# A change to a kernel

A Trainium2 kernel in raw Bass. Each change is traced through the code before it is run; then its result is given, and at the end why.

## The inputs

From the reference program:

~~~python
D_MODEL = 1024
BATCH = 1
SEQ = 512
DEPTH = 1
DEC_BATCH = 8
DEC_SEQ = 1
PAST_LEN = 4096
PAGE_SIZE = 128
N_META = 16
MLA_HEADS = 8
Q_LORA = 384
KV_LORA = 256
NOPE_DIM = 64
ROPE_DIM = 32
V_DIM = 64
ROPE_THETA = 10000.0
Q_BLOCK = 128
RET_HEADS = 4
RET_DK = 128
RET_DV = 128
RET_CHUNK = 128
D_FF = 2816
CONV_W = 3
LN_EPS = 1e-5
RMS_EPS = 1e-6
ALPHA = (2 * DEPTH) ** 0.25
BETA = (8 * DEPTH) ** -0.25
IN_SIZES = (Q_LORA, KV_LORA, ROPE_DIM, RET_HEADS * RET_DK, RET_HEADS * RET_DK, RET_HEADS * RET_DV, RET_HEADS * RET_DV, D_MODEL, D_MODEL)
N_IN = Q_LORA + KV_LORA + ROPE_DIM + 2 * RET_HEADS * RET_DK + 2 * RET_HEADS * RET_DV + 2 * D_MODEL
kernel_name = 'mla_retention_convffn_hybrid_step'
~~~

The reference program's inputs, by name, type and shape:

~~~text
x_prompt: float32 [1, 512, 1024]
x_sample: float32 [8, 1, 1024]
cache_kv_latent: float32 [1, 320, 128, 256]
cache_k_rope: float32 [1, 320, 128, 32]
state_retention: float32 [1, 8, 4, 128, 128]
state_ffn_conv: float32 [1, 8, 2, 2816]
page_table: int32 [8, 32]
meta_tokens: float32 [16, 1024]
ln0_g: float32 [1024]
ln0_b: float32 [1024]
w_in: float32 [1, 1024, 4768]
q_norm_g: float32 [1, 384]
kv_norm_g: float32 [1, 256]
w_uq: float32 [1, 384, 8, 96]
w_uk: float32 [1, 256, 8, 64]
w_uv: float32 [1, 256, 8, 64]
ret_gn_g: float32 [1, 512]
w_attn_out: float32 [1, 512, 1024]
w_ret_out: float32 [1, 512, 1024]
w_o: float32 [1, 1024, 1024]
ln1_g: float32 [1, 1024]
ln1_b: float32 [1, 1024]
w_ffn_in: float32 [1, 1024, 5632]
conv_w: float32 [1, 3, 2816]
conv_b: float32 [1, 2816]
w_ffn_out: float32 [1, 2816, 1024]
ln2_g: float32 [1, 1024]
ln2_b: float32 [1, 1024]
~~~

## The kernel

This version passes the check below. Parts that the changes do not touch are left out, as marked.

~~~python
from contextlib import ExitStack, contextmanager
import numpy as np
import concourse.bass as bass
from concourse import mybir
ALU = mybir.AluOpType
ACT = mybir.ActivationFunctionType
F32 = mybir.dt.float32
F32R = mybir.dt.float32r
I32 = mybir.dt.int32
AX = mybir.AxisListType.X
P = 128
D = 1024
KT = D // P
SEQ, META, DEC = 512, 16, 8
COLS = DEC + META + SEQ
HALF = COLS // 2
T0 = DEC + META
NT = 5
HEADS, NOPE, ROPE, VD = 8, 64, 32, 64
QD_ = NOPE + ROPE
QL, KVL = 384, 256
RH, RD = 4, 128
DFF = 2816
FT = DFF // P
PAGE, NPAGES = 128, 32
PAST = PAGE * NPAGES
NCH = 8
# ... lines 28 to 31 left out
OFF_Q, OFF_C, OFF_KR, OFF_RQ = 0, 384, 640, 672
OFF_RK, OFF_RV, OFF_RG = 1184, 1696, 2208
OFF_GA, OFF_GB = 2720, 3744
# ... lines 35 to 38 left out
def shape_constants():
# ... lines 40 to 64 left out
    sq[:, 0] = np.eye(P)
    sq[:, 1] = 1.0
    sq[:, 2] = 1.0 / P
# ... lines 68 to 74 stand in the diff
    m[:, 24] = i % 4
    m[:, 25] = 8 * (i % 4)
    for g in range(4):
        for j in range(HEADS):
            m[32 * g + j, 26 + HEADS * g + j] = 1.0
        for h in range(HEADS):
# ... lines 81 to 86 stand in the diff
    def __init__(self, sem, step=1, start=0):
        self.sem, self.step, self.n, self.term, self.inside = sem, step, start, 0, False
    def add(self, k=1):
        assert not k or not Count.looping or self.inside, f"not declared in the loop: {self.sem}"
        self.n += k
    def after(self, k=1):
        self.add(k)
        assert self.n > 0, f"a wait against zero: {self.sem}"
        return self.term + self.n * self.step
    looping = False
@contextmanager
def loop(eng, count, per):
    with eng.Fori(0, count) as i:
        begun = {}
        for c, k in per.items():
            begun[c], c.term, c.inside = c.n, i * (k * c.step), True
        Count.looping = True
        yield i
        Count.looping = False
        bad = {str(c.sem): (c.n - begun[c], k) for c, k in per.items() if c.n - begun[c] != k}
        assert not bad, f"counts per iteration differ (found, declared): {bad}"
    for c, k in per.items():
        c.n += (count - 1) * k
        c.term, c.inside = 0, False
def build(nc, ins, outs):
    ctx = ExitStack()
    with ctx:
# ... lines 114 to 120 left out
        def fixed(name, shape, dt=F32):
            n = int(np.prod(shape[1:])) * 4
            t = nc.alloc_sbuf_tensor_at(name, shape, dt, offset=base + top[0])
            top[0] += -(-n // 32) * 32
            return t
        XH = fixed("x_hi", [P, KT, COLS], F32R)
        XL = fixed("x_lo", [P, KT, COLS], F32R)
        RAW = fixed("w_raw", [P, 2, 8, SLOT_W])
        WH = fixed("w_hi", [P, 2, 8, SLOT_W], F32R)
        WL = fixed("w_lo", [P, 2, 8, SLOT_W], F32R)
        ab_off = top[0]
        AT = fixed("attn_T", [P, 4, COLS])
# ... lines 133 to 139 stand in the diff
        CSP = fixed("conv_last_T", [P, FT, 2])
        CSS = fixed("conv_new_T", [P, 2, FT, 4])
        QS = fixed("q_sample", [P, HEADS, DEC])
        EPS = fixed("eps", [P, 2])
# ... lines 144 to 148 left out
        PTI = fixed("page_table_rows", [P, DEC], I32)
        IDX = fixed("page_rows", [P, DEC, NCH + 1], I32)
        CN8 = fixed("latent_new_T", [P, 2, DEC])
        KR8 = fixed("rope_new_T", [P, DEC])
# ... lines 153 to 158 left out
        def plan(start, *items):
            got, off = [], start
            for name, shape, *dt in items:
                got.append(at(name, off, shape, *dt))
                off += -(-int(np.prod(shape[1:])) * 4 // 32) * 32
            return got, off
        IDENT, ONES, MEAN, CENTRE, CAUSAL = (SQ[:, j, :] for j in range(5))
        (XK,), e0 = plan(0, ("x_tok", [P, NT, D]))
        e0 = max(e0, 32768)
        (VR, CN, LN0), _ = plan(e0 + 21760, ("vec_rows", [P, 2, P]), ("conv_rows", [16, 2, 1408]), ("ln0_T", [P, 2 * KT]))
        (RR, HC, RQ, RK, RV, RG, SW, TP, RQD, KDEC, VTOK, KTOK0, VBLK, INT, IN0, RS, ST, OT, OC, OSQ,
         ORS), e1 = plan(
            e0, ("ret_rope", [P, 2, COLS]), ("ret_head", [P, RH, 2 * P + T0 + 8]), ("rq", [P, COLS]),
            ("rk", [P, COLS]), ("rv", [P, COLS]), ("rg", [P, COLS]), ("rot_swap", [P, COLS]),
            ("rot_tmp", [P, COLS]), ("rq_dec", [P, 4, P]), ("k_dec", [P, NT, P]), ("v_tok", [P, NT, P]),
            ("k_tok0", [P, P]), ("v_blocks", [P, DEC, P], F32R), ("inner", [P, 4, P]), ("inner0", [P, T0]),
            ("states", [P, NT, P]), ("state_s", [P, DEC, P]), ("o_T", [P, COLS]), ("o_cent", [P, COLS]),
# ... lines 176 to 188 stand in the diff
        assert PGC.shape[2] * KVL * 4 == 32768
        (PGR, SCB, PB, QRB, SSM, OL, SPART, OPART, QNW, QRW, RTT), e4 = plan(
            65536, ("pages_r", [P, 2, NPAGES, ROPE]),
# ... lines 192 to 224 left out
        PS = ctx.enter_context(nc.psum_tensor("PS", [P, 8, 512], F32))
        def pair(p, lo=0, hi=P):
            return PS[lo:hi, 2 * p:2 * p + 2, 0:HALF]
        def two(ap):
            return ap.rearrange("p (a b) -> p a b", a=2)
        def head_space(hh, lo, n, rows=P):
# ... lines 231 to 235 left out
        s_free = [sem(f"psum_free{p}") for p in range(4)]
        s_fa = [sem(f"psum_full_for_act{p}") for p in range(4)]
        s_fd = [sem(f"psum_full_for_dve{p}") for p in range(4)]
        s_act, s_dve, s_pool = sem("act_own_order"), sem("dve_own_order"), sem("pool_own_order")
        s_win = [sem(f"weights_landed{j}") for j in range(2)]
        s_whi, s_wsplit, s_done = sem("weights_hi"), sem("weights_split"), sem("slot_done")
# ... lines 242 to 262 left out
        S = sems
        w_in = ins["w_in"][0].rearrange("(k p) n -> p k n", p=P)
# ... lines 265 to 269 left out
        w_uq = ins["w_uq"][0].rearrange("(k p) h n -> p k h n", p=P)
        w_uk = ins["w_uk"][0].rearrange("(k p) h n -> p k (h n)", p=P)
        w_uv = ins["w_uv"][0].rearrange("(k p) h n -> p k (h n)", p=P)
        N_RET = 0
        N_LAT = N_RET + 2 * RH
        N_GATE = N_LAT + 3
# ... lines 276 to 290 left out
        def evac_cols(t):
            c0, r = tile_cols(t)
            return slice(c0, c0 + r), r
# ... lines 294 to 297 left out
        def _(sp):
            raw_free = Count(S["weights_split"])
            state_stored, sn, inner = Count(S["state_stored"], 16), Count(S["sn_ready"]), Count(S["inner_ready"])
            final_stored = Count(S["final_state_stored"], 16)
            out_stored = Count(S["out_stored"], 16)
# ... lines 303 to 307 left out
            def cols_slot(n, w, c0, c1, nk=8, k0=0, first=False):
                par = buf(n)
                slot(par, [(RAW[:, par, 0:nk, 0:P], w[:, k0:k0 + nk, bass.ds(c0, P)]),
                           (RAW[:, par, 0:nk, P:2 * P], w[:, k0:k0 + nk, bass.ds(c1, P)])], first)
# ... lines 312 to 333 left out
            def state_store(h):
                sp.wait_ge(inner.sem, inner.after())
                sp.dma_start(outs[4][0, 0, bass.ds(h, 1)].rearrange("h k v -> k (h v)"), RS[:, NT - 1, :]
                             ).then_inc(S["final_state_stored"], 16)
                sp.wait_ge(sn.sem, sn.after())
                sp.dma_start(sto_dram[:, :, bass.ds(h, 1), :].rearrange("k b h v -> k b (h v)"), ST[:]
                             ).then_inc(S["state_stored"], 16)
                sp.wait_ge(state_stored.sem, state_stored.after())
            state_load(0)
            sp.wait_ge(S["x_feat"], 5)
            sp.dma_start(xT_scr, XS[:]).then_inc(S["x_tok_stored"], 16)
# ... lines 345 to 351 left out
            cols_slot(N_LAT, w_in, OFF_Q, OFF_Q + P)
            par = (N_LAT + 1) % 2
            slot(par, [(RAW[:, par, :, 0:P], w_in[:, :, OFF_Q + 2 * P:OFF_Q + 3 * P]),
# ... lines 355 to 368 stand in the diff
                    src = w_uq[:, :, bass.ds(p * 2 + hh, 1), :].rearrange("p k h n -> p k (h n)")
                    sp.dma_start(UQ[:, :, hh, 0:QD_], src[:, :, 0:QD_]).then_inc(hw, 16)
                    sp.dma_start(UQ[:, :, hh, QD_:QD_ + 16], src[:, :, QD_ - 16:QD_]).then_inc(hw, 16)
# ... lines 372 to 384 stand in the diff
            store(outs[3][0, 0, 0:META, :], KRO[DEC:T0, 0, :])
# ... lines 386 to 396 stand in the diff
            cols_slot(N_MERGE + 2, w_ao, 0, P, 4)
            cols_slot(N_MERGE + 3, w_ao, 2 * P, 3 * P, 4)
            for j in range(2):
# ... lines 400 to 457 left out
        def _(pool):
# ... lines 459 to 466 left out
                ).then_inc(page_sem(b, c), 16)
            def rope_page(b):
                nc.gpsimd.indirect_dma_start(
# ... lines 470 to 481 stand in the diff
                chunk(1, c)
            def pace(b, c):
                if c >= 2:
# ... lines 485 to 514 left out
        def _(act):
            chain = Count(S["act_own_order"])
            landed = [Count(s_win[j], 16) for j in range(2)]
            reuse = Count(s_done)
            done = Count(s_done)
            fa = [Count(s_fa[p]) for p in range(4)]
            def hi(n, nk=8, first=False):
                par = buf(n)
                act.wait_ge(landed[par].sem, landed[par].after(2))
                if not first:
                    act.wait_ge(reuse.sem, reuse.after())
                nc.scalar.activation(WH[:, par, 0:nk], RAW[:, par, 0:nk], ACT.Copy).then_inc(s_whi, 1)
# ... lines 527 to 544 left out
            def feat(ks, t0, t1):
                cols = slice(tile_cols(t0)[0], sum(tile_cols(t1)))
                for k in ks:
                    src = PS[:, 4 + k // 2, 256 * (k % 2):256 * (k % 2) + 256] if t0 else PS[:, 2, T0 * k:T0 * (k + 1)]
                    last = nc.scalar.activation(XS[:, k, cols], src, ACT.Identity, scale=LN0[:, k:k + 1],
                                                bias=LN0[:, KT + k:KT + k + 1])
# ... lines 551 to 575 left out
            k_feat, q_feat, head_done = Count(S["k_feat"]), Count(S["q_feat"]), Count(S["head_done"])
            def swap(scale):
                for lo in (0, 64):
                    ins_ = nc.scalar.activation(two(SW[lo:lo + 64, :]), pair(0, 64 - lo, 128 - lo), ACT.Copy,
                                                scale=scale)
                ins_.then_inc(S["swap_ready"], 1)
            def centred():
                act.wait_ge(fa[2].sem, fa[2].after())
                nc.scalar.activation(two(OC[:]), pair(2), ACT.Copy)
                nc.scalar.activation(two(OSQ[:]), pair(2), ACT.Square).then_inc(S["sq_ready"], 1)
            def deviation():
                act.wait_ge(fa[3].sem, fa[3].after())
                nc.scalar.activation(two(ORS[:]), pair(3), ACT.Sqrt, bias=EPS[:, 0:1]).then_inc(S["sd_ready"], 1)
            sample_rows = Count(S["sample_rows"])
            def sample_rows_back():
                act.wait_ge(sample_rows.sem, sample_rows.after())
                nc.scalar.activation(SOUT[:], PS[:, 6, 0:P], ACT.Copy).then_inc(S["rows_back"], 1)
            def ret_head(prev, n_next):
# ... lines 594 to 601 left out
                act.wait_ge(done.sem, done.after())
                nc.scalar.activation(two(RV[:]), pair(1), ACT.Copy).then_inc(s_free[1], 1)
# ... lines 604 to 606 left out
                act.wait_ge(fa[0].sem, fa[0].after())
# ... lines 608 to 610 left out
                act.wait_ge(done.sem, done.after())
                if prev:
                    act.wait_ge(head_done.sem, head_done.after())
                nc.scalar.activation(two(RG[:]), pair(1), ACT.Silu).then_inc(S["g_ready"], 1)
            ret_head(False, 2)
# ... lines 616 to 655 stand in the diff
            act.sem_inc(S["gate_stored0"], 16)
            act.sem_inc(S["gate_stored1"], 16)
            def gate(g, p):
                s, m, half = g // 4, (g // 2) % 2, g % 2
                if g % 4 == 3:
                    act.wait_ge(done.sem, done.after())
                else:
                    act.wait_ge(gate_full.sem, gate_full.after())
                if g % 4 == 0:
                    act.wait_ge(stored[s].sem, stored[s].after())
                ins_ = nc.scalar.activation(SG[:, s, m, half * HALF:(half + 1) * HALF], PS[:, half, 0:HALF],
                                            ACT.Tanh, scale=0.5)
                ins_.then_inc(S[f"gate_free{half}"], 1)
# ... lines 669 to 672 left out
            def exps(s):
# ... lines 674 to 676 left out
                at_ = 16 * hh
                nc.scalar.activation(EX[0:r, hh, 0:w], head_space(hh, 0, w, r), ACT.Exp, bias=SMX[0:r, at_:at_ + 1],
                                     accum_out=SMX[0:r, at_ + 4:at_ + 5]).then_inc(S["exp_ready"], 1)
            def probs_back(s):
                t, hh = divmod(s, 2)
                act.wait_ge(probs_turned.sem, probs_turned.after())
# ... lines 683 to 686 left out
                nc.scalar.activation(PTS[0:META, hh, 0, 0:r], head_space(hh, 0, r, META), ACT.Copy
                                     ).then_inc(S["probs_back"], 1)
            def hi_quarter(n, q):
                par, k = buf(n), slice(2 * q, 2 * q + 2)
                if q == 0:
                    act.wait_ge(landed[par].sem, landed[par].after(2))
                    act.wait_ge(reuse.sem, reuse.after())
                last = nc.scalar.activation(WH[:, par, k], RAW[:, par, k], ACT.Copy)
# ... lines 695 to 703 stand in the diff
                gate(2, p)
                for s in range(2 * NT):
                    probs_back(s)
                    if s % 2:
                        gate(3 + s // 2, p)
                    if s and s + 1 < 2 * NT:
# ... lines 710 to 718 stand in the diff
                act.wait_ge(ct.sem, ct.after())
                nc.scalar.activation(CT[:, c].rearrange("p a b -> p (a b)"),
                                     PS[:, 0:2, :].rearrange("p a b -> p (a b)"), ACT.Copy
                                     ).then_inc(S["ct_act"], 1)
            def exp_sample(par):
                act.wait_ge(shifted.sem, shifted.after())
                nc.scalar.activation(PB[:, par, 0:33], SCB[:, par], ACT.Exp, scale=SCALE).then_inc(S["exp_s"], 1)
            def parts_back(a):
                act.wait_ge(scored.sem, scored.after(2))
                nc.scalar.activation(SPART[:, a, :], PS[:, 4 + a, 0:P], ACT.Copy).then_inc(S["parts_back"], 1)
# ... lines 729 to 875 left out
        def _(dve):
# ... lines 877 to 881 left out
            def lo(n, nk=8):
                par = buf(n)
                dve.wait_ge(whi.sem, whi.after())
                V.tensor_tensor(WL[:, par, 0:nk], RAW[:, par, 0:nk], WH[:, par, 0:nk].bitcast(F32), ALU.subtract
                                ).then_inc(s_wsplit, 1)
# ... lines 887 to 1025 left out
                ins_.then_inc(S["inner_ready"], 1)
            V.memset(QBL[:], 0.0)
            ret_head(0, False)
# ... lines 1029 to 1045 stand in the diff
            hd = Count(S["head_done"])
            dve.wait_ge(hd.sem, hd.after(RH))
            R0, R1 = slice(64, 96), slice(96, 128)
            def rotated(p, j):
                dve.wait_ge(chain.sem, chain.after(0))
                V.tensor_tensor(two(TQ[R0, 0, :]), pair(p, 96, 128), two(MR[R1, :]), ALU.mult)
                V.tensor_tensor(two(TQ[R0, 1, :]), pair(p, 64, 96), two(MR[R0, :]), ALU.mult).then_inc(chain.sem, 1)
                dve.wait_ge(chain.sem, chain.after())
            rotated(1, 0)
            for j in range(2):
                V.tensor_tensor(KTB[R0, j, :], TQ[R0, 0, :], TQ[R0, 1, :], ALU.add).then_inc(chain.sem, 1)
                chain.add()
# ... lines 1058 to 1064 stand in the diff
            dve.wait_ge(chain.sem, chain.after())
# ... lines 1066 to 1092 stand in the diff
                t, hh = divmod(s, 2)
                dve.wait_ge(scores.sem, scores.after())
                r, w = tile_cols(t)[1], score_width(t)
# ... lines 1096 to 1104 left out
            def normalise(s):
# ... lines 1106 to 1108 left out
                at_ = 16 * hh
# ... lines 1110 to 1113 left out
            def attn_pair(p):
# ... lines 1115 to 1129 left out
                V.tensor_copy(UKT[0:64].rearrange("p a b c -> p (a b c)"), PS[0:64, 6, :]).then_inc(S["uk_T_ready"], 1)
# ... lines 1131 to 1135 left out
                last.then_inc(s_free[3], 1)
# ... lines 1137 to 1140 left out
                for s in range(2, 2 * NT):
                    maxima(s)
                    normalise(s)
                    if s >= 6:
                        lo_quarter(N_GATE, s - 6)
                dve.wait_ge(fd[1].sem, fd[1].after())
# ... lines 1147 to 1155 stand in the diff
            lat_turned = Count(S["lat_turned"])
            def stage_query(b):
                par = b % 2
# ... lines 1159 to 1230 left out
            attn_done = Count(S["attn_done"], start=1)
# ... lines 1232 to 1485 left out
        def _(pe):
# ... lines 1487 to 1489 left out
            def tile(par, m, nk, xh, xl, k0, p, done=None, start=True, stop=True, halves=(0, 1), ks=None):
                for k in ks or range(nk):
                    for w, xs in ((WH, (xh, xl)), (WL, (xh,))):
                        for j, x in enumerate(xs):
                            for half in halves:
                                bank = 2 * p + half
                                last = T.matmul(PS[:, bank, 0:HALF], w[:, par, k, m * P:(m + 1) * P],
                                                x[:, k0 + k, half * HALF:(half + 1) * HALF],
                                                start=start and k == 0 and w is WH and j == 0,
                                                stop=stop and k == nk - 1 and w is WL)
                if done is not None:
                    last.then_inc(done, 1)
            def small(p, lhs, rhs, done):
                for half in range(2):
                    for i, (a, b) in enumerate(zip(lhs, rhs)):
                        last = T.matmul(PS[:, 2 * p + half, 0:HALF], a, b[:, half * HALF:(half + 1) * HALF],
                                        start=i == 0, stop=i == len(lhs) - 1)
                last.then_inc(done, 1)
# ... lines 1508 to 1552 left out
            def outputs():
                pe.wait_ge(inner.sem, inner.after())
                for t in range(1, NT):
                    out = PS[:, 6, P * (t - 1):P * t]
                    T.matmul(out, VTOK[:, t, :], INT[:, t - 1, :], start=True, stop=False)
                    T.matmul(out, RS[:, t - 1, :], RQD[:, t - 1, :], start=False, stop=True)
                T.matmul(PS[:, 7, 0:T0], VTOK[0:T0, 0, :], IN0[0:T0, :], start=True, stop=True).then_inc(s_fd[3], 1)
                for j in range(2):
                    last = T.matmul(PS[:, 4 + j, :], KS[0:96, :],
                                    VBLK[0:96, 4 * j:4 * j + 4, :].rearrange("p b v -> p (b v)"), start=True, stop=True)
                last.then_inc(s_fd[2], 1)
            def sample_out():
                pe.wait_ge(sn.sem, sn.after())
                for b in range(DEC):
                    rows_ = slice(32 * (b % 4), 32 * (b % 4) + 32)
                    last = T.matmul(PS[rows_, 6, 0:P], QBL[:, b, :], ST[:, b, :], start=b < 4, stop=b >= 4,
                                    skip_group_check=True)
                last.then_inc(S["sample_rows"], 1)
            rows_back = Count(S["rows_back"])
            def sample_sum():
                pe.wait_ge(rows_back.sem, rows_back.after())
                T.matmul(PS[:, 7, 32:32 + DEC], SOUT[:], SMALL[:, 58:58 + DEC], start=True, stop=True).then_inc(s_fd[3], 1)
            def centre():
                pe.wait_ge(ot.sem, ot.after())
                small(2, [CENTRE], [OT], s_fa[2])
            def variance():
                pe.wait_ge(sq.sem, sq.after())
                small(3, [MEAN], [OSQ], s_fa[3])
            def ret_head(prev):
# ... lines 1582 to 1606 left out
                for t in range(1, NT):
                    c, _ = evac_cols(t)
# ... lines 1609 to 1619 left out
                last.then_inc(s_fd[3], 1)
# ... lines 1621 to 1623 left out
                for t in range(1, NT):
                    c, _ = evac_cols(t)
                    T.matmul(PS[:, 4, P * (t - 1):P * t], RK[:, c], RQ[:, c], start=True, stop=True)
                    last = T.matmul(PS[:, 5, P * (t - 1):P * t], KDEC[:, t, :], VTOK[:, t, :], start=True, stop=True)
                last.then_inc(s_fd[2], 1)
                T.matmul(PS[0:T0, 6, 0:T0], RK[:, 0:T0], RQ[:, 0:T0], start=True, stop=True)
                T.matmul(PS[:, 6, P:2 * P], KDEC[0:T0, 0, :], VTOK[0:T0, 0, :], start=True, stop=True
                         ).then_inc(s_fd[3], 1)
            ret_head(False)
# ... lines 1633 to 1683 stand in the diff
                    if g % 4 == 0:
                        pe.wait_ge(split.sem, split.after())
                    pe.wait_ge(gate_free[half].sem, gate_free[half].after())
# ... lines 1687 to 1693 left out
                if 7 in k_range:
                    last.then_inc(s_done if g % 4 == 3 else S["gate_full"], 1)
            def scores(s):
# ... lines 1697 to 1706 left out
            def turn_probs(s):
# ... lines 1708 to 1715 left out
                last.then_inc(S["probs_turned"], 1)
            def weigh(t):
                r = tile_cols(t)[1]
                for k in range(t + 1):
                    w = P if k else META
                    for hh in range(2):
                        rows_ = slice(64 * hh, 64 * hh + 64)
                        out = PS[rows_, 2, P * (t - 1):P * t] if t else PS[rows_, 3, 0:T0]
# ... lines 1724 to 1738 stand in the diff
                    c, r = evac_cols(t)
                    if t == 0:
                        c, r = slice(DEC, T0), META
# ... lines 1742 to 1744 left out
                last.then_inc(s_fd[2], 1)
                for hh in range(2):
                    for k in range(2):
# ... lines 1748 to 1754 stand in the diff
                    for hh in range(2):
                        last = T.matmul(PS[:, 6, (2 * k + hh) * DEC:(2 * k + hh + 1) * DEC], UKT[0:NOPE, hh, k, :],
                                        QT[0:NOPE, hh, 0:DEC], start=True, stop=True)
                last.then_inc(s_fd[3], 1)
                gate(2, range(4))
                pe.wait_ge(free[2].sem, free[2].after())
                pe.wait_ge(free[3].sem, free[3].after())
# ... lines 1762 to 1764 left out
                for s in range(2 * NT):
                    turn_probs(s)
                    gate(3 + s // 2, range(4 * (s % 2), 4 * (s % 2) + 4))
                    pe.wait_ge(probs_back.sem, probs_back.after())
                    if s + 2 < 2 * NT:
                        scores(s + 2)
# ... lines 1771 to 1784 stand in the diff
            pe.wait_ge(gate_free[0].sem, gate_free[0].after())
            pe.wait_ge(gate_free[1].sem, gate_free[1].after())
# ... lines 1787 to 2117 left out
def kernel(**inputs):
# ... lines 2119 to 2124 left out
    for name in _INS:
        a = _np.ascontiguousarray(inputs[name])
        arrays[f"in_{name}_dram"] = a
        ins[name] = nc.dram_tensor(f"in_{name}_dram", a.shape, _mybir.dt.from_np(a.dtype), kind="ExternalInput").ap()
# ... lines 2129 to 2133 left out
~~~

## The check

Each version is built for the chip and then run in the instruction-level simulator with its race detector on. The run must end, and the outputs must be finite and agree with the reference within bounds. A version can fail by a data race, a semaphore race, a deadlock, NaN or inf, wrong values, a read of memory that it has not written, or a refusal by the build. The simulator fills memory that was never written with NaN and refuses most reads of bytes that still belong to an earlier tile. The race detector takes semaphore waits and drains, with what follows from them, as order. Queue order serves between TensorE's matmuls and transposes, except in the row-tile case below; on another engine it does not order a compute instruction's write after an earlier compute instruction's read, whatever the distance. It also counts as data races, when nothing orders them, two engines on one PSUM bank and 32-partition quadrant, reads included; two matmuls from different row tiles of one tiling mode into one bank and quadrant; and two Pool instructions in which different Q7 cores both read or both write the same 16 partitions, the cores being counted from each operand's start partition. A wait on an engine's compute instruction covers its earlier compute instructions. Most reads of SBUF or PSUM bytes last written under another tensor's name are refused, padding included.

## Change 1, to the kernel above

~~~diff
--- before.py
+++ after.py
@@ -68,7 +68,7 @@
     sq[:, 3] = np.eye(P) - 1.0 / P
     sq[:, 4] = np.where(i[None, :] <= i[:, None], 0.0, NEG)
     c["square"] = sq
-    m = np.zeros((P, 74), f32)
+    m = np.zeros((P, 82), f32)
     jj = np.arange(META)
     m[DEC:T0, 0:META] = np.where(jj[None, :] <= jj[:, None], 0.0, NEG)
     m[0:DEC, 16:24] = np.where(np.eye(DEC) > 0, 0.0, NEG)
@@ -81,6 +81,7 @@
             m[32 * g + h, 58 + h] = 1.0
             if g < 3:
                 m[32 * g + h, 66 + h] = 1.0
+    m[:, 74:82] = 8 * (i % 4)[:, None] + np.arange(NCH)[None, :]
     c["small"] = m
     return c
 class Count:
@@ -133,7 +134,7 @@
         BT = fixed("ret_T", [P, 4, COLS])
         TT = nc.alloc_sbuf_tensor_at("sum_T", [P, KT, COLS], F32, offset=base + ab_off)
         SQ = fixed("square_consts", [P, 5, P])
-        SMALL = fixed("small_consts", [P, 74])
+        SMALL = fixed("small_consts", [P, 82])
         VT = fixed("vectors_T", [P, 9])
         CV = fixed("conv_T", [P, 88])
         PV = fixed("conv_prev_T", [P, FT, 2 * DEC])
@@ -176,13 +177,17 @@
             ("o_sq", [P, COLS]), ("o_rstd", [P, COLS]))
         (KS, VS, QBL, SOUT), _ = plan(
             101152, ("k_stack", [P, P], F32R), ("v_stack", [P, P], F32R), ("q_diag", [P, DEC, 32]), ("state_rows", [P, P]))
-        (CTOK, QN, CNT, MR, KRT, KRO, UQ, UK, TQ, QT, KTB, VB, UKT, SG), e2 = plan(
-            32768, ("c_tok", [P, NT, KVL]), ("q_lat", [P, 3, COLS]), ("c_lat", [P, 2, COLS]),
-            ("mla_rope", [P, COLS]), ("k_rope_T", [P, COLS]), ("k_rope_tok", [P, NT, ROPE]),
-            ("w_uq", [P, 3, 2, P]), ("w_uk", [P, 2, P]), ("rope_tmp", [P, 2, COLS]), ("q_heads", [P, 2, COLS]),
-            ("k_heads", [P, 2, COLS]), ("v_pair", [P, NT, P]), ("w_uk_T", [P, 2, 2, P]),
+        (QN, CNT, MR, QSQ, RIN, TQ), e2 = plan(
+            0, ("q_lat", [P, 3, COLS]), ("c_lat", [P, 2, COLS]), ("mla_rope", [P, COLS]), ("lat_sq", [P, 3, COLS]),
+            ("lat_rms", [P, COLS]), ("rope_tmp", [P, 2, COLS]))
+        assert e2 <= e0
+        (CTOK, _, KTB, _, KRT, KRO, UQ, UK), e2 = plan(
+            32768, ("c_tok", [P, NT, KVL]), ("gap0", [P, 944]), ("k_heads", [P, 2, COLS]), ("gap1", [P, 1200]),
+            ("k_rope_T", [P, COLS]), ("k_rope_tok", [P, NT, ROPE]), ("w_uq", [P, 3, 2, P]), ("w_uk", [P, 2, P]))
+        (QT, _, VB, UKT, SG), e2 = plan(
+            61920, ("q_heads", [P, 2, COLS]), ("gap2", [P, 1072]), ("v_pair", [P, NT, P]), ("w_uk_T", [P, 2, 2, P]),
             ("gate_out", [P, 2, 2, COLS]))
-        (QSQ, RIN), _ = plan(e2, ("lat_sq", [P, 3, COLS]), ("lat_rms", [P, COLS]))
+        assert e2 == e1
         (EX, PTS), e3 = plan(e2, ("probs", [P, 2, 528]), ("probs_T", [P, 2, NT, P]))
         (PGC,), _ = plan(0, ("pages_c", [P, 2, NPAGES, KVL]))
         (CTX, QAB, UV), e3b = plan(e3, ("c_tok0", [T0, KVL]), ("q_abs", [P, 2, DEC, HEADS]), ("w_uv", [P, 2, 512]))
@@ -355,14 +360,11 @@
                        (RAW[:, par, :, P:P + 96], w_in[:, :, OFF_KR - 64:OFF_KR + ROPE])])
             sp.dma_start(RAW[:, par, :, P + 96:P + 112], w_in[:, :, OFF_KR + 16:OFF_KR + 32]).then_inc(S["kr_landed"], 16)
             sp.dma_start(RAW[:, par, :, P + 112:P + 128], w_in[:, :, OFF_KR:OFF_KR + 16]).then_inc(S["kr_landed"], 16)
-            state_store(RH - 1)
-            sp.wait_ge(final_stored.sem, final_stored.after(RH))
-            cols_slot(N_LAT + 2, w_in, OFF_C, OFF_C + P)
-            head_done = Count(S["head_done"])
-            sp.wait_ge(head_done.sem, head_done.after(RH))
             sp.wait_ge(S["x_tok_stored"], 16)
             sp.dma_start(MR[64:P, :], consts["mla_rope"].ap()).then_inc(S["idx_in"], 16)
             sp.dma_start(UV[:], w_uv).then_inc(S["idx_in"], 16)
+            cols_slot(N_LAT + 2, w_in, OFF_C, OFF_C + P)
+            state_store(RH - 1)
             def head_weights(p):
                 hw = S["head_w_landed"]
                 for hh in range(2):
@@ -372,13 +374,18 @@
                     sp.dma_start(UQ[:, :, hh, QD_ + 16:P], src[:, :, NOPE:NOPE + 16]).then_inc(hw, 16)
                 sp.dma_start(UK[:], w_uk[:, :, bass.ds(p * P, P)]).then_inc(hw, 16)
             head_weights(0)
-            tok_out = Count(S["tok_out_ready"])
             def store(dst, src):
                 sp.dma_start(dst, src).then_inc(S["out_stored"], 16)
             proj_done = Count(S["proj_done"])
             cols_slot(N_GATE, w_in, OFF_GA, OFF_GA + P)
             cols_slot(N_GATE + 1, w_in, OFF_GB, OFF_GB + P)
-            sp.wait_ge(tok_out.sem, tok_out.after())
+            with loop(sp, 3, {raw_free: 2, proj_done: 1}) as i:
+                sp.wait_ge(proj_done.sem, proj_done.after())
+                head_weights(i + 1)
+                cols_slot(N_GATE, w_in, i * 2 * P + (OFF_GA + 2 * P), i * 2 * P + (OFF_GA + 3 * P))
+                cols_slot(N_GATE + 1, w_in, i * 2 * P + (OFF_GB + 2 * P), i * 2 * P + (OFF_GB + 3 * P))
+            sp.wait_ge(s_free[3], 6)
+            sp.wait_ge(S["tok_out_ready"], 1)
             store(outs[2][0, 0, 0:META, :], CTX[DEC:T0, :])
             store(outs[2][0, 0, META:, :].rearrange("(t p) c -> p t c", p=P), CTOK[:, 1:NT, :])
             store(outs[6][0, :, 0, :], CTX[0:DEC, :])
@@ -386,11 +393,6 @@
             store(outs[3][0, 0, META:, :].rearrange("(t p) c -> p t c", p=P), KRO[:, 1:NT, :])
             store(outs[7][0, :, 0, :], KRO[0:DEC, 0, :])
             store(outs[9][0, :, 0, :], ins["state_ffn_conv"][0, :, 1, :])
-            with loop(sp, 3, {raw_free: 2, proj_done: 1}) as i:
-                sp.wait_ge(proj_done.sem, proj_done.after())
-                head_weights(i + 1)
-                cols_slot(N_GATE, w_in, i * 2 * P + (OFF_GA + 2 * P), i * 2 * P + (OFF_GA + 3 * P))
-                cols_slot(N_GATE + 1, w_in, i * 2 * P + (OFF_GB + 2 * P), i * 2 * P + (OFF_GB + 3 * P))
             sp.wait_ge(out_stored.sem, out_stored.after(7))
             cols_slot(N_MERGE, w_ro, 0, P, 4)
             cols_slot(N_MERGE + 1, w_ro, 2 * P, 3 * P, 4)
@@ -470,12 +472,13 @@
                     out=PGR[:, b % 2, :, :].rearrange("p r c -> p (r c)"), out_offset=None, in_=rope_rows,
                     in_offset=bass.IndirectOffsetOnAxis(ap=IDX[:, b, NCH:NCH + 1], axis=0)
                 ).then_inc(S[f"rope_pages{b % 2}"], 16)
-            idx = Count(S["idx_ready"])
-            pool.wait_ge(idx.sem, idx.after())
+            pool.wait_ge(S["idx_ready"], 1)
+            pool.wait_ge(S["uk_T_ready"], 4)
             for c in range(NCH):
                 chunk(0, c)
             attn_done = Count(S["attn_done"], start=1)
             pool.wait_ge(attn_done.sem, attn_done.after(4))
+            pool.wait_ge(S["out_stored"], 16 * 7)
             rope_page(0)
             rope_page(1)
             for c in range(2):
@@ -616,40 +619,41 @@
             with loop(act, RH - 1, {landed[0]: 2, landed[1]: 2, reuse: 2, done: 2, fa[0]: 2, fa[2]: 1, fa[3]: 1,
                                     q_feat: 1, k_feat: 1, head_done: 1, sample_rows: 1}):
                 ret_head(True, 2)
-            sample_rows_back()
-            centred()
-            deviation()
             kr = Count(S["kr_landed"], 16)
             act.wait_ge(kr.sem, kr.after(2))
             hi(N_LAT + 1)
-            act.wait_ge(head_done.sem, head_done.after())
-            act.wait_ge(S["x_tok_stored"], 16)
-            act.wait_ge(S["state_stored"], 16 * RH)
-            act.wait_ge(S["final_state_stored"], 16 * RH)
             act.wait_ge(fa[0].sem, fa[0].after())
             nc.scalar.activation(two(QN[:, 0, :]), pair(0), ACT.Copy).then_inc(s_free[0], 1)
+            sample_rows_back()
             act.wait_ge(done.sem, done.after())
             nc.scalar.activation(two(QN[:, 1, :]), pair(1), ACT.Copy).then_inc(s_free[1], 1)
+            hi(N_LAT + 2)
+            centred()
+            act.wait_ge(s_free[0], 2)
+            act.wait_ge(s_free[1], 2 + RH)
+            nc.scalar.activation(QSQ[:, 0:2, :], QN[:, 0:2, :], ACT.Square)
             act.wait_ge(fa[0].sem, fa[0].after())
-            nc.scalar.activation(two(QN[:, 2, :]), pair(0), ACT.Copy).then_inc(chain.sem, 1)
-            chain.add()
-            act.wait_ge(chain.sem, chain.after(0))
-            nc.scalar.activation(QSQ[:], QN[:], ACT.Square).then_inc(S["lat_sq"], 1)
-            hi(N_LAT + 2)
+            nc.scalar.activation(two(QN[:, 2, :]), pair(0), ACT.Copy).then_inc(s_free[0], 1)
+            act.wait_ge(s_free[0], 3)
+            nc.scalar.activation(QSQ[:, 2, :], QN[:, 2, :], ACT.Square).then_inc(S["lat_sq"], 1)
+            deviation()
+            act.wait_ge(done.sem, done.after())
+            hi(N_GATE)
             act.wait_ge(fa[2].sem, fa[2].after())
             nc.scalar.activation(two(RIN[:]), pair(2), ACT.Sqrt, bias=EPS[:, 1:2], scale=1.0 / QL
                                  ).then_inc(S["lat_sd"], 1)
-            act.wait_ge(done.sem, done.after())
             act.wait_ge(fa[0].sem, fa[0].after())
             nc.scalar.activation(two(CNT[:, 0, :]), pair(0), ACT.Copy).then_inc(s_free[0], 1)
             act.wait_ge(done.sem, done.after())
             nc.scalar.activation(two(CNT[:, 1, :]), pair(1), ACT.Copy).then_inc(chain.sem, 1)
+            act.wait_ge(s_free[0], 4)
             act.wait_ge(chain.sem, chain.after())
             nc.scalar.activation(QSQ[:, 0:2, :], CNT[:], ACT.Square).then_inc(S["lat_sq"], 1)
-            hi(N_GATE)
-            act.wait_ge(fa[3].sem, fa[3].after())
-            nc.scalar.activation(two(QSQ[:, 2, :]), pair(3), ACT.Sqrt, bias=EPS[:, 1:2], scale=1.0 / KVL
+            act.wait_ge(fa[1].sem, fa[1].after())
+            nc.scalar.activation(two(QSQ[:, 2, :]), pair(1), ACT.Sqrt, bias=EPS[:, 1:2], scale=1.0 / KVL
                                  ).then_inc(S["lat_sd"], 1)
+            act.wait_ge(head_done.sem, head_done.after())
+            act.wait_ge(S["x_tok_stored"], 16)
             gate_full = Count(S["gate_full"])
             stored = [Count(S[f"gate_stored{j}"], 16) for j in range(2)]
             nmax, probs_turned = Count(S["nmax_ready"]), Count(S["probs_turned"])
@@ -695,9 +699,11 @@
                 if q == 3:
                     last.then_inc(s_whi, 1)
             turn_free = Count(S["gate_free1"], start=1)
-            def gate_pair(p):
+            def gate_pair(p, first=False):
+                if first:
+                    gate(0, p)
                 hi(N_GATE + 1)
-                for g in range(2):
+                for g in range(1 if first else 0, 2):
                     gate(g, p)
                 exps(0)
                 exps(1)
@@ -710,9 +716,10 @@
                         exps(s + 1)
                     if 2 <= s < 6:
                         hi_quarter(N_GATE, s - 2)
-            with loop(act, 4, {landed[0]: 2, landed[1]: 2, reuse: 2, done: 2, gate_full: 6, stored[0]: 1,
-                               stored[1]: 1, nmax: 2 * NT, probs_turned: 2 * NT, turn_free: 4}) as p:
-                gate_pair(p)
+            gate_pair(0, True)
+            with loop(act, 3, {landed[0]: 2, landed[1]: 2, reuse: 2, done: 2, gate_full: 6, stored[0]: 1,
+                               stored[1]: 1, nmax: 2 * NT, probs_turned: 2 * NT, turn_free: 4}) as i:
+                gate_pair(i + 1)
             ct, scored, shifted = Count(S["chunk_turned"]), Count(S["half_scored"]), Count(S["shifted"])
             rope_t = Count(S["rope_turned"])
             def even_back(c):
@@ -1029,17 +1036,14 @@
             with loop(dve, RH - 1, {whi: 2, chain: 11, tok: 1, swap_ready: 2, q_feat: 1, fd[2]: 3, fd[3]: 4, state_landed: 1,
                                     sd_ready: 1, g_ready: 1, final_stored: 1}) as i:
                 ret_head(i + 1, True)
+            lo(N_LAT + 1)
             outputs_back(RH - 1)
             sample_back()
-            for c in range(NCH):
-                V.tensor_scalar(IDX[:, :, c], PTI[:], 32.0, SMALL[:, 25:26], ALU.mult, ALU.add)
-            V.tensor_scalar(IDX[:, :, NCH], PTI[:], 4.0, SMALL[:, 24:25], ALU.mult, ALU.add).then_inc(chain.sem, 1)
-            dve.wait_ge(chain.sem, chain.after())
-            for c in range(1, NCH):
-                last = V.tensor_scalar(IDX[:, :, c], IDX[:, :, c], float(c), None, ALU.add)
-            last.then_inc(S["idx_ready"], 1)
+            V.scalar_tensor_tensor(IDX[:, :, 0:NCH], PTI[:].unsqueeze(2).to_broadcast([P, DEC, NCH]), 32.0,
+                                   SMALL[:, 74:82].unsqueeze(1).to_broadcast([P, DEC, NCH]), ALU.mult, ALU.add)
+            V.tensor_scalar(IDX[:, :, NCH], PTI[:], 4.0, SMALL[:, 24:25], ALU.mult, ALU.add).then_inc(S["idx_ready"], 1)
+            lo(N_LAT + 2)
             readout(RH - 1)
-            lo(N_LAT + 1)
             dve.wait_ge(done.sem, done.after(N_LAT + 2))
             mr = Count(S["idx_in"], 16)
             dve.wait_ge(mr.sem, mr.after(2))
@@ -1058,7 +1062,7 @@
             dve.wait_ge(chain.sem, chain.after(0))
             V.tensor_scalar(KTB[R0], KTB[R0], SCALE, None, ALU.mult)
             V.tensor_tensor(KRT[0:32, :], TQ[R0, 0, :], TQ[R0, 1, :], ALU.add).then_inc(s_free[1], 1)
-            lo(N_LAT + 2)
+            lo(N_GATE)
             lat_sd = Count(S["lat_sd"])
             dve.wait_ge(lat_sd.sem, lat_sd.after())
             V.reciprocal(RIN[:], RIN[:]).then_inc(chain.sem, 1)
@@ -1066,27 +1070,27 @@
             for j in range(3):
                 last = V.scalar_tensor_tensor(QN[:, j, :], QN[:, j, :], VT[:, j:1 + j], RIN[:], ALU.mult, ALU.mult)
             last.then_inc(S["lat_normed"], 1)
-            lo(N_GATE)
             dve.wait_ge(lat_sd.sem, lat_sd.after())
             V.reciprocal(QSQ[:, 2, :], QSQ[:, 2, :]).then_inc(chain.sem, 1)
             dve.wait_ge(chain.sem, chain.after())
             for j in range(2):
                 last = V.scalar_tensor_tensor(CNT[:, j, :], CNT[:, j, :], VT[:, 3 + j:4 + j], QSQ[:, 2, :],
                                               ALU.mult, ALU.mult)
+            last.then_inc(S["lat_normed"], 1)
             V.memset(KR8[:], 0.0).then_inc(chain.sem, 1)
-            dve.wait_ge(chain.sem, chain.after())
-            last2 = V.tensor_copy(KR8[0:32, :], KRT[0:32, 0:DEC])
-            last2.then_inc(chain.sem, 1)
-            dve.wait_ge(chain.sem, chain.after())
-            V.tensor_copy(CN8[:], CNT[:, :, 0:DEC]).then_inc(S["lat_normed"], 1)
-            dve.wait_ge(fd[2].sem, fd[2].after())
-            V.tensor_copy(CTOK[:, 1:NT, :].rearrange("p (a b) c -> p a (b c)", a=2), PS[:, 4:6, :]
-                          ).then_inc(s_free[2], 1)
-            dve.wait_ge(fd[3].sem, fd[3].after())
-            V.tensor_copy(CTX[:], PS[0:T0, 6, 0:KVL])
-            V.tensor_copy(KRO[0:T0, 0, :], PS[0:T0, 7, P:P + ROPE])
-            V.tensor_copy(KRO[:, 1:NT, :], PS[:, 7, 0:P].rearrange("p (t c) -> p t c", t=4)
-                          ).then_inc(S["tok_out_ready"], 1)
+            dve.wait_ge(S["state_stored"], 16 * RH)
+            dve.wait_ge(S["final_state_stored"], 16 * RH)
+            def tokens_back():
+                dve.wait_ge(chain.sem, chain.after(0))
+                V.tensor_copy(KR8[0:32, :], KRT[0:32, 0:DEC])
+                V.tensor_copy(CN8[:], CNT[:, :, 0:DEC])
+                dve.wait_ge(fd[2].sem, fd[2].after())
+                V.tensor_copy(CTOK[:, 1:NT, :].rearrange("p (a b) c -> p a (b c)", a=2), PS[:, 4:6, :]
+                              ).then_inc(s_free[2], 1)
+                dve.wait_ge(fd[3].sem, fd[3].after())
+                V.tensor_copy(CTX[:], PS[0:T0, 6, 0:KVL])
+                V.tensor_copy(KRO[0:T0, 0, :], PS[0:T0, 7, P:P + ROPE]).then_inc(S["tok_out_ready"], 1)
+                V.tensor_copy(KRO[:, 1:NT, :], PS[:, 7, 0:P].rearrange("p (t c) -> p t c", t=4)).then_inc(s_free[3], 1)
             proj, scores = Count(S["proj_done"]), Count(S["scores_full"])
             expd = Count(S["exp_ready"])
             def maxima(s):
@@ -1147,9 +1151,12 @@
                 at_p = AT[:, bass.ds(p, 1), :].rearrange("p a c -> p (a c)")
                 V.tensor_copy(at_p[:, DEC:T0], PS[:, 3, DEC:T0])
                 V.tensor_copy(at_p[:, T0:], PS[:, 2, :]).then_inc(S["attn_done"], 1)
-            with loop(dve, 4, {whi: 2, chain: 4 + 2 * NT * 2, fd[1]: 2, fd[2]: 2, fd[3]: 2, proj: 1,
-                               scores: 2 * NT, expd: 2 * NT}) as p:
-                attn_pair(p)
+            chain.add()
+            attn_pair(0)
+            tokens_back()
+            with loop(dve, 3, {whi: 2, chain: 4 + 2 * NT * 2, fd[1]: 2, fd[2]: 2, fd[3]: 2, proj: 1,
+                               scores: 2 * NT, expd: 2 * NT}) as i:
+                attn_pair(i + 1)
             ct_o, s_full, scored = Count(S["odd_turned"]), Count(S["s_full"]), Count(S["half_scored"])
             bank_free, mxt, mxs = Count(S["s_bank_free"]), Count(S["mx_turned"]), Count(S["mx_spread"])
             exp_s, sums, pv_full = Count(S["exp_s"]), Count(S["sum_spread"]), Count(S["pv_full"])
@@ -1633,51 +1640,39 @@
             with loop(pe, RH - 1, {split: 2, k_feat: 1, q_feat: 1, g_ready: 1, inner: 1, sn: 1, ot: 1, sq: 1, sd: 1,
                                    tok: 1, free[1]: 1, rows_back: 1}):
                 ret_head(True)
-            outputs()
-            sample_out()
-            sample_sum()
-            centre()
-            variance()
-            pe.wait_ge(sd.sem, sd.after())
-            pe.wait_ge(g_ready.sem, g_ready.after())
-            lat_sq, lat_sd, normed_l = Count(S["lat_sq"]), Count(S["lat_sd"]), Count(S["lat_normed"])
+            lat_sq, normed_l = Count(S["lat_sq"]), Count(S["lat_normed"])
             pe.wait_ge(split.sem, split.after())
             tile(0, 0, 8, XH, XL, 0, 0, s_fa[0])
-            tile(0, 1, 8, XH, XL, 0, 1, s_done)
+            outputs()
+            pe.wait_ge(g_ready.sem, g_ready.after())
+            tile(0, 1, 8, XH, XL, 0, 1, ks=range(4))
+            sample_out()
+            tile(0, 1, 8, XH, XL, 0, 1, s_done, ks=range(4, 8))
             pe.wait_ge(split.sem, split.after())
             pe.wait_ge(free[0].sem, free[0].after())
-            tile(1, 0, 8, XH, XL, 0, 0, s_fa[0])
+            tile(1, 0, 8, XH, XL, 0, 0, ks=range(2))
+            sample_sum()
+            tile(1, 0, 8, XH, XL, 0, 0, ks=range(2, 4))
+            centre()
+            tile(1, 0, 8, XH, XL, 0, 0, s_fa[0], ks=range(4, 8))
             pe.wait_ge(free[1].sem, free[1].after())
-            tile(1, 1, 8, XH, XL, 0, 1, s_done)
+            tile(1, 1, 8, XH, XL, 0, 1, ks=range(2))
+            variance()
+            tile(1, 1, 8, XH, XL, 0, 1, s_done, ks=range(2, 8))
+            pe.wait_ge(split.sem, split.after())
+            pe.wait_ge(free[0].sem, free[0].after())
+            tile(0, 0, 8, XH, XL, 0, 0, ks=range(4))
             pe.wait_ge(lat_sq.sem, lat_sq.after())
             small(2, [ONES] * 3, [QSQ[:, j, :] for j in range(3)], s_fa[2])
-            pe.wait_ge(split.sem, split.after())
-            tile(0, 0, 8, XH, XL, 0, 0, s_fa[0])
+            tile(0, 0, 8, XH, XL, 0, 0, s_fa[0], ks=range(4, 8))
             pe.wait_ge(free[1].sem, free[1].after())
             tile(0, 1, 8, XH, XL, 0, 1, s_done)
-            pe.wait_ge(lat_sq.sem, lat_sq.after())
-            small(3, [ONES] * 2, [QSQ[:, j, :] for j in range(2)], s_fa[3])
-            pe.wait_ge(lat_sd.sem, lat_sd.after(2))
-            pe.wait_ge(normed_l.sem, normed_l.after(2))
-            for t in range(1, NT):
-                c, _ = evac_cols(t)
-                for j in range(2):
-                    at_ = (t - 1) % 2 * KVL + j * P
-                    last = T.transpose(PS[:, 4 + (t - 1) // 2, at_:at_ + P], CNT[:, j, c], IDENT)
-            last.then_inc(s_fd[2], 1)
-            for j in range(2):
-                T.transpose(PS[0:T0, 6, j * P:(j + 1) * P], CNT[:, j, 0:T0], IDENT)
-            for t in range(1, NT):
-                c, _ = evac_cols(t)
-                T.transpose(PS[:, 7, ROPE * (t - 1):ROPE * t], KRT[0:ROPE, c], IDENT[0:ROPE, 0:ROPE])
-            T.transpose(PS[0:T0, 7, P:P + ROPE], KRT[0:ROPE, 0:T0], IDENT[0:ROPE, 0:ROPE]).then_inc(s_fd[3], 1)
-            tok_out = Count(S["tok_out_ready"])
             pe.wait_ge(free[0].sem, free[0].after())
             pe.sem_inc(S["gate_free0"], 1)
             pe.sem_inc(S["gate_free1"], 1)
             gate_free = [Count(S[f"gate_free{j}"]) for j in range(2)]
             head_w, uk_T, q_heads = Count(S["head_w_landed"], 16), Count(S["uk_T_ready"]), Count(S["q_heads_ready"])
-            probs, probs_back, attn = Count(S["probs_ready"]), Count(S["probs_back"]), Count(S["attn_done"])
+            probs, probs_back, attn = Count(S["probs_ready"]), Count(S["probs_back"]), Count(S["attn_done"], start=1)
             def gate(g, k_range=range(8)):
                 half = g % 2
                 if 0 in k_range:
@@ -1724,15 +1719,48 @@
                         last = T.matmul(out, VB[0:w, k, rows_], PTS[0:w, hh, k, 0:r], start=k == 0, stop=k == t,
                                         skip_group_check=True)
                 return last
-            def attn_pair(p):
+            def project_queries(hh):
+                small(2 + hh, [UQ[:, k, hh, :] for k in range(3)], [QN[:, k, :] for k in range(3)], s_fd[2 + hh])
+            def project_keys():
+                small(1, [UK[:, k, :] for k in range(2)], [CNT[:, k, :] for k in range(2)], s_fd[1])
+            def first_projections():
+                gate(0)
+                pe.wait_ge(lat_sq.sem, lat_sq.after())
+                small(1, [ONES] * 2, [QSQ[:, j, :] for j in range(2)], s_fa[1])
                 pe.wait_ge(head_w.sem, head_w.after(7))
-                pe.wait_ge(free[2].sem, free[2].after())
-                small(2, [UQ[:, k, 0, :] for k in range(3)], [QN[:, k, :] for k in range(3)], s_fd[2])
-                pe.wait_ge(free[3].sem, free[3].after())
-                small(3, [UQ[:, k, 1, :] for k in range(3)], [QN[:, k, :] for k in range(3)], s_fd[3])
+                pe.wait_ge(normed_l.sem, normed_l.after())
+                project_queries(0)
+                pe.wait_ge(sd.sem, sd.after())
+                project_queries(1)
+                pe.wait_ge(normed_l.sem, normed_l.after())
+                project_keys()
+                gate(1)
+            def projections():
+                pe.wait_ge(head_w.sem, head_w.after(7))
+                for hh in range(2):
+                    pe.wait_ge(free[2 + hh].sem, free[2 + hh].after())
+                    project_queries(hh)
                 pe.wait_ge(attn.sem, attn.after())
-                small(1, [UK[:, k, :] for k in range(2)], [CNT[:, k, :] for k in range(2)], s_fd[1])
+                project_keys()
                 gate(0)
+            def turn_tokens():
+                for t in range(1, NT):
+                    c, _ = evac_cols(t)
+                    for j in range(2):
+                        at_ = (t - 1) % 2 * KVL + j * P
+                        last = T.transpose(PS[:, 4 + (t - 1) // 2, at_:at_ + P], CNT[:, j, c], IDENT)
+                last.then_inc(s_fd[2], 1)
+                for j in range(2):
+                    T.transpose(PS[0:T0, 6, j * P:(j + 1) * P], CNT[:, j, 0:T0], IDENT)
+                for t in range(1, NT):
+                    c, _ = evac_cols(t)
+                    T.transpose(PS[:, 7, ROPE * (t - 1):ROPE * t], KRT[0:ROPE, c], IDENT[0:ROPE, 0:ROPE])
+                T.transpose(PS[0:T0, 7, P:P + ROPE], KRT[0:ROPE, 0:T0], IDENT[0:ROPE, 0:ROPE]).then_inc(s_fd[3], 1)
+            def attn_pair(p, first=False):
+                if first:
+                    first_projections()
+                else:
+                    projections()
                 pe.wait_ge(free[2].sem, free[2].after())
                 pe.wait_ge(free[3].sem, free[3].after())
                 for t in range(NT):
@@ -1748,7 +1776,8 @@
                         last = T.transpose(PS[0:NOPE, 6, (2 * hh + k) * P:(2 * hh + k + 1) * P],
                                            UK[:, k, hh * NOPE:(hh + 1) * NOPE], IDENT)
                 last.then_inc(S["proj_done"], 1)
-                gate(1)
+                if not first:
+                    gate(1)
                 pe.wait_ge(uk_T.sem, uk_T.after())
                 pe.wait_ge(q_heads.sem, q_heads.after())
                 for k in range(2):
@@ -1771,14 +1800,16 @@
                     if s % 2:
                         last = weigh(s // 2)
                 last.then_inc(s_fd[1], 1)
-                pe.sem_inc(s_free[2], 1)
-                pe.sem_inc(s_free[3], 1)
-            pe.wait_ge(tok_out.sem, tok_out.after())
-            pe.sem_inc(s_free[3], 1)
+                if first:
+                    turn_tokens()
+                else:
+                    pe.sem_inc(s_free[2], 1)
+                    pe.sem_inc(s_free[3], 1)
             pe.sem_inc(S["attn_done"], 1)
-            with loop(pe, 4, {head_w: 7, free[2]: 3, free[3]: 3, split: 2, gate_free[0]: 4, gate_free[1]: 4, uk_T: 1,
-                              q_heads: 1, probs: 2 * NT, probs_back: 2 * NT, attn: 1}) as p:
-                attn_pair(p)
+            attn_pair(0, True)
+            with loop(pe, 3, {head_w: 7, free[2]: 3, free[3]: 3, split: 2, gate_free[0]: 4, gate_free[1]: 4, uk_T: 1,
+                              q_heads: 1, probs: 2 * NT, probs_back: 2 * NT, attn: 1}) as i:
+                attn_pair(i + 1)
             pe.wait_ge(attn.sem, attn.after())
             pe.wait_ge(free[2].sem, free[2].after())
             pe.wait_ge(free[3].sem, free[3].after())
~~~

### Trace

1. Hunks in order.
   - `small` grows 74 to 82 columns, with 74:82 = 8*(i%4)+c.
   - The `plan` calls place QN, CNT, MR, QSQ, RIN and TQ from 0; CTOK, KTB, KRT, KRO, UQ and UK from 32768; QT, VB, UKT and SG from 61920.
   - SP: MR/UV loads and slot N_LAT+2 move before `state_store(RH-1)`. Token stores move after the head loop, behind `s_free[3]` 6 and `tok_out_ready` 1.
   - Pool: waits on `uk_T_ready` 4 and `out_stored` 112.
   - ACT: latent tail reordered, new waits on `s_free[0]`/`s_free[1]`, `fa[1]` used, pair 0 peeled.
   - DVE: IDX in two instructions, `lo` calls moved, `tokens_back` after pair 0.
   - PE: tail interleaved by `ks`, first projections peeled, token transposes after pair 0.

2. Space. COLS = 536, so one row is 2144 bytes. First plan: 6432+4288+2144+6432+2144+4288 = 25728, below e0 = 32768. Retention plan from 32768: RR 37056, HC 41664, RQ 43808, RK 45952, RV 48096, RG 50240, SW 52384, TP 54528, RQD 56576, KDEC 59136, VTOK 61696, KTOK0 62208, VBLK 66304, INT 68352, IN0 68448, RS 71008, ST 75104, then four rows to e1 = 83680. Third new plan: 61920+4288+4288+2560+2048+8576 = 83680, so `assert e2 == e1` holds. SMALL grows by 32 padded bytes.

3. Overlaps with the last retention head. KTB covers RQ and RK; RV and RG lie in `gap1`; KRT and KRO cover SW/TP; UQ (53536 to 56608) covers TP, RQD and 32 bytes of KDEC; UK covers KDEC. VB (70496 to 73056) covers RS[:, 4] and ST, UKT the rest of ST, and SG covers OT, OC, OSQ and ORS.

4. Can `head_weights(0)` overwrite RQD under `outputs()`? SP first runs `state_store(RH - 1)`, which waits `inner` and `sn`. New sample states need banks 4 and 5 from the last matmuls of `outputs()`, behind `s_fd[2]`, and those follow the RQD matmuls on PE. The DVE line raising `sn_ready` is left out; the dataflow requires this order. Whether `readout` uses TP is also left out.

5. VB over RS[:, 4] and ST: DVE now holds `wait_ge(S["state_stored"], 16 * RH)` and `final_state_stored`, both before `attn_pair(0)`. SG: ACT waits `head_done` and `x_tok_stored` before the gates. KTB and KRT are written after `readout(RH - 1)` and `done.after(N_LAT + 2)`, which follows `outputs()` on PE. These orders hold.

6. QN at 0 covers XK, a prologue buffer. MR at 10720 is loaded after `x_feat` 5 and `x_tok_stored`. XS's address is left out; ACT now writes QN before its own `x_tok_stored` wait, so this rests on XS lying elsewhere.

7. IDX. PTI*32 + SMALL[:, 74:82] equals the old 32*page + 8*(p%4) + c. Shapes are [P, 8, 8] on all three; there is no PSUM operand, and integers this small are exact in fp32. `idx_ready` rides on the later instruction and covers the first.

8. ACT waits on its own counts. Increments of `s_free[0]` here: QN0, QN2, CNT0; waits 2, 3, 4. This needs a prologue value of 1. For `s_free[1]`: RH from RV plus QN1 plus a prologue 1 gives 6 = 2+RH. Could it hang if the prologue value is 0? The prologue is left out; both constants agree on the same base of 1. KRT's DVE increment cannot substitute for QN1's: it needs `s_done` 10, whose tile waits `free[1]` from QN1.

9. Run of the tail.
   - ACT `hi(9)` needs `s_done` 8, which is met. DVE `lo(9)` follows.
   - PE does slot 8 tile 0 and `outputs()`, then waits `g_ready` and does half of tile 1, `sample_out`, the rest (`s_done` 9).
   - ACT copies QN0, then the rows, then QN1.
   - PE has split 9 and `free[0]`; `sample_sum` has `rows_back`; `centre` has `ot` after DVE `sample_back`.
   - ACT `hi(10)` needs `s_done` 9, then `centred`. PE `variance` follows `sq`.
   - DVE `lo(10)` comes before `readout`, so PE gets split 10 without waiting for `sd`.
   - `small(2)` has `lat_sq`, raised after `centred` read pair 2.
   - ACT `deviation`, `done` 10, then `hi(11)` with reuse 10; DVE `lo(11)` comes before `lat_sd`.
   No cycle appears.

10. Split accumulations. `start` needs k == 0 and `stop` k == 7, so ranges 0:4/4:8 and 0:2/2:8 give one of each. Matmuls in between go to banks 4 to 7, while the open groups sit in banks 0 to 3. The Trainium skill's PSUM page limits a clear of written-bits to the bank and quadrants written, so the partial sums survive.

11. PE `free[0]` waits: slots 9 and 10 and before the gates, three against QN0, QN2, CNT0. `free[1]`: two against QN1 and KRT. ACT `done`: 9, 10, 11. These balance.

12. First projections. `small(1)` enters banks 2 and 3 after `lat_sq` 2, which follows ACT's read of pair 1. `project_queries(0)` enters pair 2 after `lat_normed` 1, following RIN's square root. `project_queries(1)` enters pair 3 after `sd`, raised by ACT's read. `project_keys` enters pair 1 after `lat_normed` 2, which follows `lat_sd` 2. Gate 0 uses bank 0 once `free[0]` is met. ACT's first gate comes before `hi(12)`, matching PE, which issues it first.

13. Free counts of pairs 2 and 3 in pair 0: two DVE increments, two PE waits; then `tokens_back` gives the third and pair 1 begins with that wait. In later pairs `sem_inc` gives the third. `attn`: start 1 with the PE `sem_inc`, so pair 1 waits 2, pair 2 waits 3, pair 3 waits 4, and the end waits 5. Pool's `after(4)` is 5.

14. DVE `chain`: the KR8 memset raises 1, `chain.add()` takes it before `attn_pair(0)`, and `tokens_back` waits that count before copying into KR8. The IDX increment and its wait were removed together. `fd[2]` and `fd[3]` are consumed in PE's order.

15. Token transposes write banks 4 to 7 after the last `probs_back`; `weigh` and DVE's read stay in banks 2 and 3. CNT and KRT remain intact.

16. Pages. PGC slot 0 is 0 to 32768, over QN, CNT, MR and TQ. Is it filled too early? `uk_T_ready` 4 is raised in pair 3 by the DVE copy of keys' transposes, issued on PE after all projections and after `free[2]`/`free[3]` from the query evacuation. The exact lines in DVE's `attn_pair` that call `rotated` are left out. Slot 1 covers CTOK and KRO; Pool waits `attn_done` 5 and all seven stores.

17. SP stores. `tok_out_ready` now covers CTX, CTOK and KRO row 0, since earlier DVE work is included; the last KRO copy raises `s_free[3]`. The wait for 6 is exact if the base is 3, since pair 0 adds 3; a lower base only delays it. The base is left out. Head weights i+1 are loaded after `proj_done`, behind the UK transposes.

18. Weighing. No fault follows from printed lines. The riskiest access is the page load into slot 0 over QN, CNT and TQ, closed by `pool.wait_ge(S["uk_T_ready"], 4)`. Remaining doubt is the literal semaphore values and the hidden users of TP and XS. The forecast is a pass; a data race would be the likeliest failure.

Verdict before the run: it passes the check (chance of passing: 75 in 100).

### Result

The version passed the check. It also gave the right result on a Trainium2 chip.

## Why change 1 passed

A near version failed with a data race:

~~~text
RaceCondition: Single-core race (core 0)
READ(rg_84) without proper synchronization with prior op WRITE(w_uq_116) that updates head_w_landed to 16, but this READ only waited on head_w_landed >= 0. The prior op is SDMA packets on HWDGE queue of SP (qSPDynamicHW) engines 0,1,2,3,4,5,6,7,8,9,10,11,12,13,14,15 (#53 on engine 0).
Prior Instruction I-271 :  SP DMACopy wait:S[state_stored]>=64 out=[dt.float32@w_uq_116_set:[[768, 128], [256, 3], [1, 96]]] in=[dt.float32@in_w_uq_dram_set:[[768, 128], [98304, 3], [1, 96]]] queue=qSPDynamicHW mode=Copy oob_is_err=True cce_op=AluOpType.bypass single_packet=False ant_dge_precooked=True  update:S[head_w_landed]+=16
[cut]
~~~

From that version to this one:

~~~diff
--- before.py
+++ after.py
@@ -183,5 +183,5 @@
         assert e2 <= e0
         (CTOK, _, KTB, _, KRT, KRO, UQ, UK), e2 = plan(
-            32768, ("c_tok", [P, NT, KVL]), ("gap0", [P, 944]), ("k_heads", [P, 2, COLS]), ("gap1", [P, 128]),
+            32768, ("c_tok", [P, NT, KVL]), ("gap0", [P, 944]), ("k_heads", [P, 2, COLS]), ("gap1", [P, 1200]),
             ("k_rope_T", [P, COLS]), ("k_rope_tok", [P, NT, ROPE]), ("w_uq", [P, 3, 2, P]), ("w_uk", [P, 2, P]))
         (QT, _, VB, UKT, SG), e2 = plan(
~~~

The easiest place to break was the first weight load after SP's removed wait, `sp.wait_ge(head_done.sem, head_done.after(RH))`. The last thing SP does before `head_weights(0)` is now `state_store(RH - 1)`, which ends at `state_stored` 64. The stores do not wait for the last head's `readout(RH - 1)`.

The new layout makes that safe for `rg`, which occupies bytes 48096 to 50240. With `("gap1", [P, 1200])`, 4800 bytes starting at 45952, KRT starts at 50752, KRO at 52896 and UQ at 53536. None of the tensors in the three new `plan` calls lies over `rg`. Slot 1 of `PGC` does, but its pages are loaded much later.

With `[P, 128]` the gap is 512 bytes, so UQ starts at 49248, and its first 384-byte run ends at 49632, inside `rg`. The message names that pair: I-271, which waited `state_stored` >= 64 and writes `w_uq`, and a read of `rg_84` that had waited only for `head_w_landed` >= 0. The reader's line is not shown; it is likely in the readout.

The deciding rule comes from the code's offsets and the message: a DMA write and another engine's read of the same bytes need a semaphore order. `state_stored` orders SP after the state stores, not after the gate's readers. In the kernel before the change SP's `head_done` wait stood before `head_weights(0)` and before the load of `MR`, which lay over `rg` there (48608 to 50752); `UQ` already started at 53536. The line that raises `head_done` is not printed, so that it follows the readers of `rg` is inferred.

The trace in hindsight. The forecast was right. Step 3 decided it: "RV and RG lie in `gap1`", with UQ at 53536, matches the recount. It stated the placement without saying that RG is still read while the weights land, and step 18 named the page load as the riskiest access instead. Steps 4, 6, 8, 16 and 17 rested on left-out lines: the users of TP, the address of XS, the prologue counts, the lines in DVE's `attn_pair` that call `rotated` and the base of `s_free[3]`. The pass settles these for the simulator's check. The chip run shows a right result there, not the absence of every race.

To carry over. When a change drops a wait before a DMA load and relies on placement instead, add up the byte offsets of the load's destination and check them against every buffer that is still to be read, gap sizes included.
